# A change to a kernel

A Trainium2 kernel in raw Bass. Each change is traced through the code before it is run; then its result is given, and at the end why.

## The inputs

From the reference program:

~~~python
D_MODEL = 1024
BATCH = 1
SEQ = 256
DEPTH = 2
GRID_W = 64
NA_HEADS = 8
NA_HEAD_DIM = 64
NA_WIDTH = NA_HEADS * NA_HEAD_DIM
NA_ROWS = 8
NA_COLS = 16
Q_BLOCK_COLS = 16
KEY_BAND_COLS = Q_BLOCK_COLS + NA_COLS
N_COL_BLOCKS = GRID_W // Q_BLOCK_COLS
F_GROUPS = 4
F_GROUP_DIM = 128
F_WIDTH = F_GROUPS * F_GROUP_DIM
IN_COLS = 3 * NA_WIDTH + F_WIDTH + 2 * D_MODEL
D_FF = 2816
RMS_EPS = 1e-6
HEAD_DIM = 64
ROT_DIM = HEAD_DIM // 4
ROPE_THETA = 500000.0
NORM_EPS = 1e-6
Q_BLOCK = 128
SB_HEADS = 4
NSA_HEADS = 8
NSA_GROUPS = 2
NSA_HPG = NSA_HEADS // NSA_GROUPS
NSA_CMP_LEN = 32
NSA_CMP_STRIDE = 16
NSA_CMP_HIDDEN = 2 * HEAD_DIM
NSA_SEL_LEN = 64
NSA_SEL_N = 16
NSA_WINDOW = 512
NSA_FORCED_SCORE = 1.0e4
DSA_HEADS = 4
DSA_IDX_HEADS = 8
DSA_IDX_DIM = 32
DSA_IDX_ROT = DSA_IDX_DIM // 4
DSA_TOPK = 256
SB_W = SB_HEADS * HEAD_DIM
NSA_QW = NSA_HEADS * HEAD_DIM
NSA_KVW = NSA_GROUPS * HEAD_DIM
DSA_QW = DSA_HEADS * HEAD_DIM
D_IN = sum(IN_WIDTHS)
def setup_inputs(seed=0):
    out = dict(first_inputs(seed))
    for name, value in second_inputs(seed + 1).items():
        if name != "x":
            out[name + "_2"] = value
    return out
def setup_inputs(seed=0):
    import zlib
    import numpy as np
    out = dict(_drawn_inputs(seed))
    spreads = {}
    factors = {'ffn1_norm_2': 3.031,
     'nsa_q_norm_2': 8.0,
     'nsa_k_norm_2': 8.0,
     'dsa_q_norm_2': 8.0,
     'dsa_k_norm_2': 8.0,
     'ffn2_norm_2': 4.496}
    for name, (base, spread) in spreads.items():
        noise = np.random.default_rng([zlib.crc32(name.encode()), seed]).standard_normal(out[name].shape)
        drawn = base * np.exp(spread * noise) if base else spread * noise
        out[name] = jnp.asarray(drawn.astype(out[name].dtype))
    for name, factor in factors.items():
        out[name] = (out[name] * factor).astype(out[name].dtype)
    return out
~~~

## The kernel

This version passes the check below. Parts that the changes do not touch are left out, as marked.

~~~python
from contextlib import ExitStack
import numpy as np
from concourse import mybir
F32 = mybir.dt.float32
F32R = mybir.dt.float32r
ACT = mybir.ActivationFunctionType
ALU = mybir.AluOpType
AX = mybir.AxisListType
P = 128
D = 1024
KD = D // P
T = 256
TT = T // P
DFF = 2816
# ... lines 15 to 25 left out
GRID_W, NA_ROWS, NA_COLS = 64, 8, 16
# ... lines 27 to 29 left out
SB_HEADS, NSA_HEADS, NSA_GROUPS, DSA_HEADS = 4, 8, 2, 4
IDX_HEADS, IDX_DIM, TOPK = 8, 32, 64
# ... lines 32 to 36 left out
class Stream:
# ... lines 38 to 51 left out
        at = slice(0, 2 * CH) if part == 0 else slice(2 * CH, SLOT)
# ... lines 53 to 67 left out
    def round_hi(self, act, part, base, slot, by=1, behind=2):
# ... lines 69 to 73 left out
    def round_half(self, act, base, slot, c, done, came=None):
# ... lines 75 to 80 left out
        at = slice(c * CH, (c + 1) * CH)
# ... lines 82 to 85 left out
    def rest(self, eng, part, slot, parity):
        eng.wait_ge(self.hi_done[part], slot + 1)
        eng.wait_ge(self.split[part], slot + 2)
        eng.tensor_tensor(
            self.lo[part][:, parity], self.raw[part][:, parity],
            self.hi[part][:, parity].bitcast(F32), ALU.subtract).then_inc(self.split[part], 1)
    def rest_half(self, eng, slot, parity, c, came, count, done):
        eng.wait_ge(came, count)
        eng.wait_ge(self.split[0], slot + 2)
        at = slice(c * CH, (c + 1) * CH)
        eng.tensor_tensor(
            self.lo[0][:, parity, at], self.raw[0][:, parity, at],
            self.hi[0][:, parity, at].bitcast(F32), ALU.subtract).then_inc(done, 1)
    def first_load(self, sp, piece, came):
        at = slice(piece * HALF, (piece + 1) * HALF)
        sp.dma_start(self.raw[0][:, 0, at], self.dram[0][:, at]).then_inc(came, 16)
    def second_load(self, sp, c, came):
        at = slice(c * CH, (c + 1) * CH)
# ... lines 104 to 106 left out
        at = slice(piece * HALF, (piece + 1) * HALF)
        self.nc.scalar.copy(self.hi[0][:, 0, at], self.raw[0][:, 0, at]).then_inc(done, 1)
    def first_lo(self, dve, piece, came, count, done):
        dve.wait_ge(came, count)
        at = slice(piece * HALF, (piece + 1) * HALF)
        dve.tensor_tensor(
            self.lo[0][:, 0, at], self.raw[0][:, 0, at],
            self.hi[0][:, 0, at].bitcast(F32), ALU.subtract).then_inc(done, 1)
# ... lines 115 to 117 left out
    def chunk(self, pe, base, slot, c):
        part = c // 2
        if c != 1:
            pe.wait_ge(self.split[part], base + slot + 3)
        return self.parts(slot, c)
    def parts(self, slot, c):
        part = c // 2
        at = slice((c % 2) * CH, (c % 2) * CH + CH)
# ... lines 126 to 131 left out
    def early_lo(self, dve, base, slot, done):
        dve.wait_ge(self.hi_done[0], base + slot + 1)
        dve.tensor_tensor(
            self.lo[0][:, 1 - slot % 2], self.raw[0][:, slot % 2],
            self.hi[0][:, 1 - slot % 2].bitcast(F32), ALU.subtract).then_inc(done, 1)
    def unsplit(self, pe, base, slot, c):
        part, parity = c // 2, slot % 2
        if c != 1:
            pe.wait_ge(self.loaded[part][parity], 8 * (base + slot - parity) + 16)
        at = slice((c % 2) * CH, (c % 2) * CH + CH)
        return self.raw[part][:, parity, at]
    def taken(self, last, c):
        last.then_inc(self.used[c // 2], 1)
# ... lines 145 to 151 left out
def masked_scores(nc, out, neg_max, scores, bias, scale):
    return nc.vector.tensor_tensor_reduce(out, scores, bias, scale, 3.0e38, ALU.add, ALU.min,
                                          neg_max)
class Marks:
    def __init__(self, sem, prefix, totals, before=None):
# ... lines 157 to 162 left out
    def inc(self, instruction, name):
        self.made[name] += 1
        instruction.then_inc(self.sem[name], 1)
    def need(self, eng, layer, name, k):
        eng.wait_ge(self.sem[name], self.first[name] + layer * self.totals[name] + k)
    def after(self, eng, name):
        eng.wait_ge(self.sem[name], self.first[name] + self.made[name])
# ... lines 170 to 207 left out
    s.py = [ps(f"ps_y{i}", [P, HALF], F32) for i in range(4)]
    s.pa = [ps(f"ps_aux{i}", [P, HALF], F32) for i in range(2)]
# ... lines 210 to 242 left out
    at = (c0 % 2) * T
# ... lines 244 to 251 left out
def root(s, n):
# ... lines 253 to 255 left out
        for j, bias in ((0, s.eps[:, 0:1]), (1, s.eps_square)):
# ... lines 257 to 261 left out
    else:
        nc.scalar.activation(s.rms[:, 0:TT], s.py[0][:, 0:TT], ACT.Sqrt, bias=s.eps[:, 0:1],
                             scale=1.0 / D).then_inc(s.rms_ready, 1)
def first_norm_rows(s, n):
# ... lines 266 to 268 left out
    s.nc.scalar.copy(s.first_rows, s.py[3][:, 0:T]).then_inc(s.rbc_ready, 1)
def joint_gains(s):
# ... lines 271 to 274 left out
    nc.vector.tensor_tensor(s.joint_weights[:, :, 1], s.fgain[:], s.fgain[:],
                            ALU.mult).then_inc(s.joint_ready, 1)
    dve.wait_ge(s.joint_ready, 1)
    nc.vector.tensor_scalar(s.joint_weights[:, :, 1], s.joint_weights[:, :, 1], EPS, None, ALU.add)
    nc.vector.tensor_tensor(s.gains[X2], s.fgain[:], s.par2_all[:, 0, 0:KD],
                            ALU.mult).then_inc(s.joint_ready, 1)
def rescale(s, n, k0, k1):
    dve = s.nc.vector
    dve.wait_ge(s.rbc_ready, spread_count(n) + 1)
    for k in range(k0, k1):
        s.nc.vector.scalar_tensor_tensor(s.x[:, k], s.x[:, k], s.fgain[:, k:k + 1],
                                         s.first_rows, ALU.mult, ALU.mult).then_inc(s.rescaled, 1)
def lead_scalar(s, w, base, slot0, n):
# ... lines 288 to 298 left out
    for k in range(KD):
        act.wait_ge(s.x_ready, NS * n + SUM_OF[k] + 1)
        nc.scalar.activation(s.xh[:, k], s.x[:, k], ACT.Copy,
                             scale=g[:, k:k + 1]).then_inc(s.xh_ready, 1)
        if k % 2 == 1:
            squares(s, n, k // 2)
def first_scalar(s, w):
    nc, act = s.nc, s.nc.scalar
    g = s.gains[0]
    def xh(k):
        act.wait_ge(s.x_came[k // 2], 16)
        nc.scalar.activation(s.xh[:, k], s.x[:, k], ACT.Copy,
                             scale=g[:, k:k + 1]).then_inc(s.xh_ready, 1)
# ... lines 312 to 330 left out
    base, slot, c, factor = came
# ... lines 332 to 339 left out
def enter(s, w, n, came):
# ... lines 341 to 346 left out
    def low(k):
        dve.wait_ge(s.xh_ready, KD * n + k + 1)
        nc.vector.scalar_tensor_tensor(s.xl[:, k], s.x[:, k], g[:, k:k + 1],
                                       s.xh[:, k].bitcast(F32), ALU.mult, ALU.subtract).then_inc(
# ... lines 351 to 362 left out
def first_enter(s, w):
    nc, dve = s.nc, s.nc.vector
    g = s.gains[0]
    def low(k):
        dve.wait_ge(s.xh_ready, k + 1)
        nc.vector.scalar_tensor_tensor(s.xl[:, k], s.x[:, k], g[:, k:k + 1],
                                       s.xh[:, k].bitcast(F32), ALU.mult, ALU.subtract).then_inc(
# ... lines 370 to 403 left out
def inverse(s, n):
    s.nc.vector.wait_ge(s.rms_ready, n + 1)
    width = 2 * TT if n == X2 else TT
    s.nc.vector.reciprocal(s.rcol[:, 0:width], s.rms[:, 0:width]).then_inc(s.rcol_ready, 1)
    s.nc.vector.wait_ge(s.rcol_ready, n + 1)
    s.nc.vector.tensor_copy(s.rcol_hi[:, 0:width], s.rcol[:, 0:width]).then_inc(s.rcol_rounded, 1)
    s.nc.vector.wait_ge(s.rcol_rounded, n + 1)
    s.nc.vector.tensor_tensor(s.rcol_lo[:, 0:width], s.rcol[:, 0:width],
                              s.rcol_hi[:, 0:width].bitcast(F32),
                              ALU.subtract).then_inc(s.rcol_split, 1)
def inverse_rows(s, n):
    s.nc.vector.wait_ge(s.rows_done, spread_count(n))
    s.nc.vector.tensor_copy(s.rbc[:], s.py[1][:, 0:T]).then_inc(s.rbc_ready, 1)
# ... lines 417 to 438 left out
def column_rows(s, bank, first):
    for i in range(TT):
        toks = bank[:, i * P:(i + 1) * P]
        col = slice(first + i, first + i + 1)
        s.nc.tensor.matmul(toks, s.rcol_lo[:, col].to_broadcast([P, P]), s.ident_r[:],
                           start=True, stop=False)
        last = s.nc.tensor.matmul(toks, s.rcol_hi[:, col].to_broadcast([P, P]), s.ident_r[:],
                                  start=False, stop=True)
# ... lines 447 to 464 left out
    last = nc.tensor.matmul(bank[:, 0:T], lo[:, cols], s.xh[:, k], start=False, stop=False)
    if k > 0:
        last = by_hi()
    return last
def both_high(s, bank, part, k, stop=False):
    return s.nc.tensor.matmul(bank[:], part[0][:, k * P:(k + 1) * P],
                              s.xlh[:, k].rearrange("p j t -> p (j t)"), start=k == 0, stop=stop)
def high_low(s, bank, part, k, stop=True):
# ... lines 473 to 483 left out
def ffn_up(s, w, base, slot):
    pe = s.nc.tensor
    gate, bank = w.parts(slot, 0), s.pj[slot % 2]
# ... lines 487 to 492 left out
        last = s.nc.tensor.matmul(bank[:, 0:T], gate[1][:, k * P:(k + 1) * P], s.xh[:, k],
                                  start=False, stop=k == KD - 1)
    w.taken(last, 0)
    up, bank = w.parts(slot, 1), s.pa[slot % 2]
# ... lines 497 to 500 left out
        last = s.nc.tensor.matmul(bank[:, 0:T], up[1][:, k * P:(k + 1) * P], s.xh[:, k],
                                  start=False, stop=k == KD - 1)
# ... lines 503 to 510 left out
        for bank, part in three:
# ... lines 512 to 516 left out
        for bank, part in three:
# ... lines 518 to 522 left out
        for bank, part in three:
# ... lines 524 to 526 left out
        last = high_low(s, s.pj[1], gate1, k)
# ... lines 528 to 556 left out
        last = high_low(s, s.pa[1], up1, k)
# ... lines 558 to 585 left out
    for pair in (4, 6):
# ... lines 587 to 599 left out
        last = low(s.pj[1], gate1, k)
# ... lines 601 to 609 left out
        last = low(s.pa[1], up1, k)
    w.taken(last, 1)
def ffn_down(s, w, base, slot, h_count, stop=False):
# ... lines 613 to 618 left out
        last = product(nc, y_region(s, c, c + 1), (hi[:, cols], lo[:, cols]),
                       (s.hh[:, par], s.hl[:, par]), False, stop and c % 2 == 1)
# ... lines 621 to 643 left out
        last = nc.tensor.matmul(y_region(s, c, c + 1), lo[:, c * P:(c + 1) * P], s.hh[:, par],
                                start=False, stop=False)
# ... lines 646 to 663 left out
        at = s.act[:, slot % 2]
# ... lines 665 to 683 left out
def ffn_vector(s, w, base, slot0, n, f, came):
# ... lines 685 to 691 left out
    def scale_gate(before, k, rows):
        p = k % 2
        dve.wait_ge(s.gate_added, c0 + before + k + 1)
        nc.vector.tensor_tensor(s.act[:, p], s.act[:, p], rows, ALU.mult).then_inc(
# ... lines 696 to 701 left out
    def scale_up(before, k, rows):
        p = k % 2
        dve.wait_ge(s.up_added, c0 + before + k + 1)
        nc.vector.tensor_tensor(s.hid[:, p], s.hid[:, p], rows, ALU.mult).then_inc(s.up_scaled, 1)
    def hidden(before, k):
# ... lines 707 to 709 left out
        nc.vector.tensor_tensor(s.hid[:, p], s.act[:, p], s.hid[:, p],
                                ALU.mult).then_inc(s.hid_done, 1)
# ... lines 712 to 714 left out
        nc.vector.tensor_tensor(s.hl[:, p], s.hid[:, p], s.hh[:, p].bitcast(F32),
                                ALU.subtract).then_inc(s.h_ready, 1)
# ... lines 717 to 778 left out
def normed_vector(s, mark, g, n, between=None):
    nc, dve = s.nc, s.nc.vector
    dve.wait_ge(s.rbc_ready, spread_count(n))
    def scale(p):
# ... lines 783 to 802 left out
def normed_scalar(s, mark, layer, p0=0, p1=KD // 2):
# ... lines 804 to 811 left out
MIX1_TOTALS = dict(
    v_ready=2, u_ready=2, q_hi=4, q_ready=4, k_hi=4, k_ready=4, dft1_done=4, dft1_ready=4, dft2_done=4,
    dft_hi=4, dft_ready=4, gate_ready=16, scores_done=JOBS1, biased=JOBS1,
    exp_ready=2 * JOBS1, inv_sum=JOBS1, probs_ready=JOBS1, probsT_done=JOBS1,
    probsT_ready=JOBS1, pv_done=JOBS1, o_hi=JOBS1, o_ready=JOBS1, sigmoid_ready=16, gated=8,
# ... lines 817 to 832 left out
    m.oh = sb("m1_attn_hi", [P, PAIRS, T], F32R)
    m.ol = sb("m1_attn_lo", [P, PAIRS, T], F32R)
    m.gate = s.over
    m.bias = sb("m1_rel_bias", [P, TT, NA_HEADS, T], F32)
    m.sc = sb("m1_scores", [P, 2, 2, T], F32)
    m.pT = sb("m1_probsT", [P, 2, 4, P], F32)
    m.nmax = sb("m1_neg_max", [P, 2, 2], F32)
    m.sum = sb("m1_exp_sum", [P, 2, 2], F32)
    m.inv = sb("m1_inv_exp_sum", [P, 2, 2], F32)
# ... lines 842 to 844 left out
def project(s, w, base, slot0, q, out, xn=None, between=None):
    nc, pe = s.nc, s.nc.tensor
    slot, c = slot0 + q // 3, q % 3
# ... lines 848 to 854 left out
        part = hi[:, k * P:(k + 1) * P]
# ... lines 856 to 862 left out
        last = nc.tensor.matmul(out, lo[:, k * P:(k + 1) * P], s.nh[:, k], start=False,
                                stop=k == KD - 1)
    w.taken(last, c)
def wide_part(s, w, base, slot0, q0, j, banks, xh, xl, n=None):
# ... lines 867 to 877 left out
def project_wide(s, w, base, slot0, q0, banks, xn=None):
# ... lines 879 to 900 left out
def mix1_tensor(s, m, mark, w, base, slot0, n, layer):
    nc, pe = s.nc, s.nc.tensor
    def need(name, k):
        mark.need(pe, layer, name, k)
# ... lines 905 to 936 left out
    def scores(job):
        pair, i = divmod(job, TT)
        if job >= 1:
            need("biased", job)
        toks = slice(i * P, (i + 1) * P)
        for q, k in ((m.qh, m.kl), (m.ql, m.kh), (m.qh, m.kh)):
            for e in range(2):
                rows = slice(e * DH, (e + 1) * DH)
                last = nc.tensor.matmul(s.py[e][:, 0:T], q[rows, pair, toks], k[rows, pair],
                                        start=k is m.kl, stop=q is m.qh and k is m.kh)
        mark.inc(last, "scores_done")
    def gate(idx):
        if idx >= 2:
            need("gate_ready", idx - 1)
        project(s, w, base, slot0, Q_GATE + idx, s.pj[idx % 2][:, 0:T])
    def turn(job):
        b = job % 2
        need("probs_ready", job + 1)
        if job >= 2:
            need("probsT_ready", job - 1)
        else:
            need("dft_ready", job + 1)
        for e in range(2):
            for kc in range(TT):
                last = nc.tensor.transpose(s.py[2 + b][:, (e * 2 + kc) * P:(e * 2 + kc + 1) * P],
                                           m.sc[:, b, e, kc * P:(kc + 1) * P], s.ident[:])
        mark.inc(last, "probsT_done")
    def values(job):
        pair, b = job // TT, job % 2
        need("probsT_ready", job + 1)
        if job >= 2:
            need("o_ready", job - 1)
        elif job == 0:
            need("dft_ready", 4)
        for e in range(2):
            head = 2 * pair + e
            for kc in range(TT):
                last = nc.tensor.matmul(s.pa[b][e * DH:(e + 1) * DH, 0:P],
                                        m.v[:, kc, head * DH:(head + 1) * DH],
                                        m.pT[:, b, e * 2 + kc], start=kc == 0, stop=kc == TT - 1)
        mark.inc(last, "pv_done")
    def branch(c, j):
        q = Q_Y + c
        hi, lo = w.chunk(pe, base, slot0 + q // 3, q % 3)
        h_, l_ = ((m.oh, m.ol), (m.fh, m.fl))[j]
        for k in range(PAIRS):
            if c == 0 and j == 0:
                need("o_ready", TT * (k + 1))
            cols = slice((j * PAIRS + k) * P, (j * PAIRS + k + 1) * P)
            last = product(nc, s.pj[c % 2][:, j * T:(j + 1) * T], (hi[:, cols], lo[:, cols]),
                           (h_[:, k], l_[:, k]), k == 0, k == PAIRS - 1)
        if j == 0:
            w.taken(last, q % 3)
# ... lines 990 to 992 left out
    for job in range(JOBS1):
# ... lines 994 to 1013 left out
def mix1_scalar(s, m, mark, w, base, slot0, n, layer):
    nc, act = s.nc, s.nc.scalar
    def need(name, k):
        mark.need(act, layer, name, k)
# ... lines 1018 to 1034 left out
    for i in range(TT):
        mark.inc(nc.scalar.activation(m.u[:, i], s.py[2 + i][:], ACT.Copy,
                                      scale=s.rcol[:, i:i + 1]), "u_ready")
# ... lines 1038 to 1047 left out
    def gate(idx):
        q = Q_GATE + idx
        feed(q)
        w.wait_taken(act, base, slot0 + q // 3, q % 3)
        mark.inc(nc.scalar.copy(m.gate[:, idx // 2, idx % 2], s.pj[idx % 2][:, 0:T]), "gate_ready")
    def sigmoid(c):
        for j in range(2):
            need("gate_ready", 2 * c + j + 1)
            col = 3 * KD + j * KD + c
            mark.inc(nc.scalar.activation(m.gate[:, c, j], m.gate[:, c, j], ACT.Sigmoid,
                                          bias=s.par1_all[:, layer, col:col + 1]),
                     "sigmoid_ready")
    def exponent(job):
        need("biased", job + 1)
        b = job % 2
        for e in range(2):
            mark.inc(nc.scalar.activation(m.sc[:, b, e], m.sc[:, b, e], ACT.Exp, scale=-1.0,
                                          bias=m.nmax[:, b, e:e + 1],
                                          accum_out=m.sum[:, b, e:e + 1]), "exp_ready")
    for job in range(JOBS1 + 1):
# ... lines 1068 to 1093 left out
def mix1_vector(s, m, mark, w, base, slot0, n, layer):
    nc, dve = s.nc, s.nc.vector
    def need(name, k):
        mark.need(dve, layer, name, k)
# ... lines 1098 to 1134 left out
    for job in range(JOBS1 + 2):
        b = job % 2
        if job < JOBS1:
            pair, i = divmod(job, TT)
# ... lines 1139 to 1156 left out
        if job >= 2:
# ... lines 1158 to 1160 left out
            oh, ol = m.oh[:, (job - 2) // TT, toks], m.ol[:, (job - 2) // TT, toks]
            mark.inc(nc.vector.tensor_copy(oh, s.pa[b][:, 0:P]), "o_hi")
# ... lines 1163 to 1167 left out
    def gated(c):
# ... lines 1169 to 1187 left out
        for part, slot in MERGE1_LOWS.get(c, ()):
# ... lines 1189 to 1197 left out
GATES = 3 * KD
P2_SBQ, P2_WIDE, P2_CMP, P2_REST, P2_G0, P2_Y = 0, 4, 20, 24, 26, 50
P2_GATE = list(range(P2_G0, P2_Y))
# ... lines 1201 to 1204 left out
NG = NSA_HEADS + DSA_HEADS + 2 * NSA_GROUPS + 1
NORM_W = NG * DH
ZN_DV, ZN_NVW = NORM_W, NORM_W + DH
ZN_W = ZN_NVW + NSA_GROUPS * DH
ZI_IK, ZI_IW, ZI_GATE, ZI_NVS, ZI_DK = 256, 288, 296, 320, 448
NQ_W, ROT = NSA_HEADS * DH, DH // 4
KD_AT = (NSA_HEADS + DSA_HEADS) * DH
NKV = 2 * NSA_GROUPS + 1
SBW = T + P
REPLACED = -3.0e38
NSA_JOBS = [(p, i, br) for p in range(NSA_HEADS // 2) for i in range(TT) for br in (1, 2)]
DSA_JOBS = [(p, i, 3) for p in range(DSA_HEADS // 2) for i in range(TT)]
JOBS = NSA_JOBS + DSA_JOBS
GROUPS = [(p, i) for p in range((NSA_HEADS + DSA_HEADS) // 2) for i in range(TT)]
# ... lines 1219 to 1242 stand in the diff
    xg_done=1, xb_ready=1, gate_ready=24, hid_ready=2,
    part_ready=1, sum_done=1, silu_exp=1, cmp2_done=1, kc_raw=1, square_ready=4, ms_ready=2, root_ready=2, vec_step=64,
    iq_turned=1, iqd_ready=1, k_turned=1, q_turned=1, k_ready=1, kc_dup=1, iqT_done=1, ikT_done=1,
    iqT_ready=1, ikT_ready=1, qT_done=3, qT_ready=3, kT_done=3, kT_ready=3, kcT_done=1,
    kcT_ready=1, vbd_ready=1, gate_exp=1, gate_sig=1, idx_done=2, relu_ready=8, acc_ready=16,
    dbias_ready=2, cs_done=1, cs_ready=1, cexp_ready=1, cp_ready=1, pcT_done=1, pcT_ready=1,
    scores_done=20, biased=20, exp_ready=40, inv_sum=20,
    probs_ready=20, probsT_done=20, probsT_ready=20, pv_done=20, o_hi=12, o_ready=12,
    sigmoid_ready=KD + 1, gated=16, summed=16, m_hi=8, m_ready=8, xn_raw=4, xn_hi=4, xn_ready=4)
PAR2 = NORM_W + DH + 2 * DH + 2 * (CMP_LEN // 2)
def mix2_state(sb, s):
# ... lines 1254 to 1261 left out
    oh = sb("m2_attn_hi", [P, 8, T], F32R)
    ol = sb("m2_attn_lo", [P, 8, T], F32R)
# ... lines 1264 to 1270 left out
    m.oh = oh
    m.ol = ol
# ... lines 1273 to 1287 left out
    m.gate = ([s.squares[:].rearrange("p i d -> p (i d)")[:, g * T:] for g in range(8)]
             + [s.over[:].rearrange("p k j t -> p (k j t)")[:, g * T:] for g in range(16)])
    m.part = s.act[:, 0]
# ... lines 1291 to 1299 left out
    m.turn = [m.qT[:, j] for j in range(4)]
# ... lines 1301 to 1303 left out
    m.scs = (sc[:, 0], sc[:, 1], zv[:, 0])
    m.dbias = s.act
    m.m8 = sb("m2_top8", [P, 8], F32)
    m.iws = sb("m2_index_w", [P, TT, IDX_HEADS], F32)
    m.gsig = sb("m2_branch_gates", [P, TT, 3 * NSA_HEADS], F32)
    m.cs = sk[:, 1].rearrange("p (i h c) -> p i h c", i=TT, c=CB)
    m.cmx = sb("m2_cmp_max", [P, 2, TT * NSA_HEADS], F32)
    m.nmax = sb("m2_neg_max", [P, 2, 2], F32)
    m.sum = sb("m2_exp_sum", [P, 2, 2], F32)
    m.inv = sb("m2_inv_exp_sum", [P, 2, 2], F32)
# ... lines 1314 to 1316 left out
    m.causal = sb("m2_causal", [P, TT, T], F32)
# ... lines 1318 to 1325 left out
def mix2_tensor(s, m, mark, w, base, slot0, n, layer):
    nc, pe = s.nc, s.nc.tensor
    def need(name, k):
        mark.need(pe, layer, name, k)
    def gate(g, between=None):
        if g < 2:
            need("dm_ready", 3 + g)
        else:
            need("gate_ready", g - 1)
        if g == 0:
            need("ikT_ready", 1)
        project(s, w, base, slot0, P2_GATE[g], s.pj[g % 2][:, 0:T], between=between)
# ... lines 1338 to 1351 left out
        sp, bank = m.sw[:, h % 2], s.pj[h % 2]
# ... lines 1353 to 1388 left out
        last = raw_part(k0, k, s.pa[0])
# ... lines 1390 to 1402 left out
    for a in range(2):
        for g in range(NSA_GROUPS):
            at = T + (a * NSA_GROUPS + g) * DH
            for i in range(TT):
                for e in range(2):
                    col = (a * NSA_GROUPS + g) * P + i * DH
# ... lines 1409 to 1421 left out
        slot, c = slot0 + q // 3, q % 3
# ... lines 1423 to 1446 left out
        last = nc.tensor.transpose(s.pj[0][:, i * P:(i + 1) * P],
                                   m.ikdup[:, i].rearrange("p e d -> p (e d)"), s.ident[:])
# ... lines 1449 to 1457 left out
    width = ZN_W - NORM_W
# ... lines 1459 to 1477 left out
    def index(i):
        kw = (i + 1) * P
# ... lines 1480 to 1507 left out
    def turn_queries():
        need("q_turned", 1)
        for c3, bank in enumerate((3, 0, 1)):
# ... lines 1511 to 1514 left out
            for cc in range(2):
                c = 2 * c3 + cc
                for i in range(TT):
                    last = nc.tensor.transpose(s.py[bank][:, cc * T + i * P:cc * T + (i + 1) * P],
                                               m.zn[:, i, c * P:(c + 1) * P], s.ident[:])
            mark.inc(last, "qT_done")
    gate(3, turn_queries)
# ... lines 1522 to 1525 left out
    for i in range(TT):
        for p in range(NSA_HEADS // 2):
            last = nc.tensor.matmul(s.pa[0][:, i * P + p * 2 * CB:i * P + (p + 1) * 2 * CB],
                                    m.qT[:, p, i * P:(i + 1) * P],
                                    m.kcbd[:, p // 2].rearrange("p e c -> p (e c)"))
    mark.inc(last, "cs_done")
    need("kT_ready", 3)
    need("qT_ready", 3)
# ... lines 1534 to 1549 stand in the diff
            last = nc.tensor.transpose(s.pa[0][:, i * P:(i + 1) * P],
                                       m.cs[:, i].rearrange("p h c -> p (h c)"), s.ident[:])
        mark.inc(last, "pcT_done")
    def values(job0):
        pair = job0 // 2
        if pair == 0:
            need("cs_ready", 1)
            need("pcT_ready", 1)
        else:
            need("o_ready", pair)
        for job in (job0, job0 + 1):
            p, i, br = JOBS[job]
            out = out_bank(s, job0)[:, (job % 2 if br == 3 else 0) * P:][:, 0:P]
            if br == 1:
                nc.tensor.matmul(out, m.vbd[:, 2 * p:2 * p + 2].rearrange("p h d -> p (h d)"),
                                 m.pcT[:, i * P:(i + 1) * P], start=True, stop=False)
            need("probsT_ready", job + 1)
            for e in range(2):
                for kc in range(i + 1):
                    v = {1: m.zi[:, kc, ZI_NVS + p // 2 * DH:][:, 0:DH],
                         2: m.zn[:, kc, ZN_NVW + p // 2 * DH:][:, 0:DH],
                         3: m.zn[:, kc, ZN_DV:ZN_DV + DH]}[br]
                    last = nc.tensor.matmul(out[e * DH:(e + 1) * DH], v,
                                            m.pT[:, job % 2, e * (i + 1) + kc],
                                            start=br == 3 and kc == 0, stop=kc == i and br != 1)
            mark.inc(last, "pv_done")
# ... lines 1576 to 1582 stand in the diff
            rows = slice(e * DH, (e + 1) * DH)
# ... lines 1584 to 1612 stand in the diff
                   else s.pa[c % 2][:, 0:T])
# ... lines 1614 to 1620 stand in the diff
    fed = [6]
    def need(name, k):
        mark.need(act, layer, name, k)
    def chunk(q, wait=True):
        while fed[0] <= q:
            part, slot = (1, fed[0] // 3 + 1) if fed[0] % 3 == 0 else (0, fed[0] // 3 + 2)
            if fed[0] % 3 == 2 and slot == REST_SLOT:
                w.early_hi(act, base, slot0 + slot)
            elif fed[0] % 3 != 1 and (part, slot) not in UNSPLIT:
                w.round_hi(act, part, base, slot0 + slot, 1 + UNSPLIT_AFTER.get((part, slot), 0),
                           1 if (part, slot) == (0, REST_SLOT + 1) else 2)
            fed[0] += 1
        if wait:
            w.wait_taken(act, base, slot0 + q // 3, q % 3)
    def gate_out(g):
        q = P2_GATE[g]
        w.wait_taken(act, base, slot0 + q // 3, q % 3)
        mark.inc(nc.scalar.copy(m.gate[g][:, 0:T], s.pj[g % 2][:, 0:T]), "gate_ready")
    def gate(g):
        chunk(P2_GATE[g], False)
        gate_out(g)
    def wide(b, dests):
# ... lines 1643 to 1646 left out
        for i in range(TT):
            bank = s.py[2 * (b % 2) + i]
            if b == 0:
                mark.inc(nc.scalar.activation(dests[i], bank[:], ACT.Copy,
                                              scale=s.rcol[:, i:i + 1]), "wide_ready")
# ... lines 1652 to 1734 left out
    for c3, bank in enumerate((3, 0, 1)):
        if c3 == 2:
            w.wait_taken(act, base, slot0 + P2_GATE[3] // 3, P2_GATE[3] % 3)
            mark.inc(nc.scalar.copy(m.gate[3][:, 0:T], s.pj[1][:, 0:T]), "gate_ready")
        need("qT_done", c3 + 1)
        mark.inc(nc.scalar.copy(m.qT[:, 2 * c3:2 * c3 + 2].rearrange("p a t -> p (a t)"),
                                s.py[bank][:]), "qT_ready")
    chunk(P2_GATE[3], False)
    need("cs_ready", 1)
    mark.inc(nc.scalar.activation(m.cs[:], m.cs[:], ACT.Exp), "cexp_ready")
    def sigmoids(c):
        need("gate_ready", 3 * c + 3)
        for g, width in ((3 * c, 3),) if c != 2 else ((6, 2), (8, 1)):
            at = m.gate[g][:, 0:width * T]
            mark.inc(nc.scalar.activation(at, at, ACT.Sigmoid), "sigmoid_ready")
    def turned(job):
        if job >= 2:
            need("pv_done", job - 1)
# ... lines 1753 to 1779 stand in the diff
    for c in range(KD):
        need("summed", 2 * c + 2)
        mark.inc(nc.scalar.copy(s.nh[:, c], m.m[c]), "m_hi")
        if c + 2 < KD:
            sigmoids(c + 2)
        if c in MERGE2_CASTS:
# ... lines 1786 to 1788 left out
def mix2_vector(s, m, mark, w, base, slot0, n, layer):
    nc, dve = s.nc, s.nc.vector
    def need(name, k):
        mark.need(dve, layer, name, k)
    def step(ins):
        mark.inc(ins, "vec_step")
        mark.after(dve, "vec_step")
    def after(name):
        mark.after(dve, name)
# ... lines 1798 to 1813 left out
    for j, slot, c in ((1, 1, 0), (0, 0, 2)):
# ... lines 1815 to 1852 left out
    def turn(x, half, cos, sin, name, bufs):
        shape = list(x.shape[:-1]) + [half]
        x1, x2 = x[..., 0:half], x[..., half:2 * half]
        size = 1
        for dim in shape[1:]:
            size *= dim
        t = []
        for buf in bufs:
            flat = buf[:, 0:size]
            t.append(flat.rearrange("p (i g f) -> p i g f", i=shape[1], f=half) if len(shape) == 4
                     else flat)
        for out, a, table in ((t[0], x1, cos), (t[1], x2, sin), (t[2], x2, cos), (t[3], x1, sin)):
            last = nc.vector.tensor_tensor(out, a, table.to_broadcast(shape), ALU.mult)
        step(last)
        nc.vector.tensor_tensor(x1, t[0], t[1], ALU.subtract)
        mark.inc(nc.vector.tensor_tensor(x2, t[2], t[3], ALU.add), name)
# ... lines 1869 to 1873 left out
        shape = [P, TT, h1 - h0, width]
# ... lines 1875 to 1892 left out
    for at, g in ((KD_AT, gq), (keys, gdq), (last_key, gq)):
        n_heads = 4 if at == KD_AT else 1
        k = m.par[:, at:at + n_heads * DH].rearrange("p (g f) -> p g f", f=DH)[:, :, ROT:DH]
        last = nc.vector.tensor_tensor(
            k, k, g.rearrange("p (g f) -> p g f", g=1)[:, :, ROT:DH].to_broadcast(
                [P, n_heads, DH - ROT]), ALU.mult)
# ... lines 1899 to 1952 left out
    def accumulate(i, h):
        kw = (i + 1) * P
# ... lines 1955 to 1957 left out
        at = cq * kw + (0 if i else e % 2 * T)
# ... lines 1959 to 1985 left out
    qscale = m.stat[:, 1].rearrange("p (i g) -> p i g", i=TT)
# ... lines 1987 to 2001 left out
        last = nc.vector.tensor_copy(m.kcbd[rows, :, e],
                                     s.pa[1][rows, 0:2 * CB].rearrange("p (g c) -> p g c", c=CB))
# ... lines 2004 to 2006 left out
    def sort_round(i, r):
        kw = (i + 1) * P
        acc, work, causal = m.acc[:, i, 0:kw], m.work[:, i, 0:kw], m.causal[:, i, 0:kw]
# ... lines 2010 to 2029 left out
    step(nc.vector.tensor_tensor(
        m.cs[:], m.cmask[:].rearrange("p i (h c) -> p i h c", h=1).to_broadcast(
            [P, TT, NSA_HEADS, CB]), m.cs[:], ALU.subtract))
    def over_keys(x):
        return x.rearrange("p (n c) -> p n c", c=1).to_broadcast([P, TT * NSA_HEADS, CB])
    step(nc.vector.tensor_reduce(m.cmx[:, 0], cs, AX.X, ALU.max))
    step(nc.vector.tensor_scalar(m.cmx[:, 0], m.cmx[:, 0], 0.1 * MASKED, None, ALU.max))
    mark.inc(nc.vector.tensor_tensor(cs, cs, over_keys(m.cmx[:, 0]), ALU.subtract), "cs_ready")
    def compressed():
        need("cexp_ready", 1)
        step(nc.vector.tensor_reduce(m.cmx[:, 1], cs, AX.X, ALU.add))
        step(nc.vector.tensor_scalar(m.cmx[:, 1], m.cmx[:, 1], 1e-30, None, ALU.max))
        step(nc.vector.reciprocal(m.cmx[:, 1], m.cmx[:, 1]))
        after("gate_sig")
        g0 = m.gsig[:].rearrange("p i (h r) -> p i h r", r=3)[:, :, :, 0]
# ... lines 2045 to 2106 stand in the diff
        need("m_hi", c + 1)
        mark.inc(nc.vector.tensor_tensor(s.nl[:, c], m.m[c], s.nh[:, c].bitcast(F32),
                                         ALU.subtract), "m_ready")
    low(0, 18)
    for c in range(KD):
# ... lines 2112 to 2114 left out
        mark.inc(nc.vector.tensor_tensor(m.gy[:, b].rearrange("p j t -> p (j t)"), m.gate[g][:, 0:2 * T],
                                         s.pj[b][:], ALU.mult), "gated")
        mark.inc(nc.vector.tensor_tensor(m.gz[:, b, 0], m.gate[g + 2][:, 0:T], s.pa[b][:, 0:T],
                                         ALU.mult), "gated")
        need("gated", 2 * c + 1)
# ... lines 2120 to 2125 left out
        for part, slot in MERGE2_LOWS.get(c, ()):
# ... lines 2127 to 2144 left out
def build(nc, a):
    with ExitStack() as ctx:
# ... lines 2147 to 2192 left out
        def _(sp):
# ... lines 2194 to 2203 left out
            for layer in range(LAYERS):
# ... lines 2205 to 2208 left out
                sp.dma_start(m1.bias[:], a["rel_bias"][layer]).then_inc(s.mixer_loaded, 16)
# ... lines 2210 to 2302 left out
def ffn_chunks(w_in, w_out):
    gate, up, down = columns(w_in[:, :DFF]), columns(w_in[:, DFF:]), row_chunks(w_out)
# ... lines 2305 to 2314 left out
def relative_bias(rpb):
# ... lines 2316 to 2318 left out
    inside = (c[None, :] >= start[:, None]) & (c[None, :] < start[:, None] + NA_COLS)
# ... lines 2320 to 2332 left out
def mix2_chunks(w_in, w_gate, w1, br_a, br_b, br_c, w_out):
# ... lines 2334 to 2338 left out
    rest = cat(dv, nvw)
    width = rest.shape[1]
    rest = rest.reshape(2, 4, P, width).transpose(0, 2, 1, 3).reshape(2, P, 4 * width)
# ... lines 2342 to 2353 left out
def rope_table(pos, rot):
    inv = np.float32(500000.0) ** (-np.arange(0, rot, 2, dtype=np.float32) / np.float32(rot))
    ang = pos.astype(np.float32)[:, None] * inv[None, :]
    return np.stack([np.cos(ang), np.sin(ang)], axis=1)
def block2_constants():
# ... lines 2359 to 2366 left out
    return dict(
        causal=tiles(mask(t[None, :] <= t[:, None])),
# ... lines 2369 to 2390 left out
    for n, chunk in enumerate(chunks):
# ... lines 2392 to 2416 left out
~~~

## The check

Each version is built for the chip and then run in the instruction-level simulator with its race detector on. The run must end, and the outputs must be finite and agree with the reference within bounds. A version can fail by a data race, a semaphore race, a deadlock, NaN or inf, wrong values, a read of memory that it has not written, or a refusal by the build. The simulator fills memory that was never written with NaN and refuses most reads of bytes that still belong to an earlier tile.

## Change 1, to the kernel above

~~~diff
--- before.py
+++ after.py
@@ -1219,24 +1219,20 @@
 def job_group(job):
     p, i, br = JOBS[job]
     return (p + (NSA_HEADS // 2 if br == 3 else 0)) * TT + i
-VALUES_AT = {(job | 1) + 2 if job < len(JOBS) - 2 else len(JOBS): job for job in range(0, len(JOBS), 2)}
-LAST_STEP = len(JOBS)
+TWOS = len(JOBS) // 2
 def score_bank(s, job, e):
-    pair = ((s.py[0], s.py[1]), (s.py[3], s.pa[1]))[job % 2]
-    return pair[e][:, 0:(JOBS[job][1] + 1) * P]
+    at = job % 2 * T
+    return s.py[e][:, at:at + (JOBS[job][1] + 1) * P]
 def out_bank(s, job):
     return s.pa[job // (len(JOBS) - 2)]
-GATE_AT = dict(zip(list(range(18)) + [19, 20], range(4, GATES)))
-TURN_LAG = 2
+LOOP_GATE = GATES - len(JOBS)
 MERGE2_CASTS = {0: (1, 18), 1: (0, 19), 3: (1, 19), 4: (0, 20), 5: (1, 20), 6: (0, 21), 7: (1, 21)}
 MERGE2_LOWS = {2: ((1, 18),), 3: ((0, 19),), 6: ((1, 19), (0, 20))}
 MERGED_LOWS = {1: 0, 2: 1, 5: 2, 7: 3}
-PCT_AT = 2
-GATE_SPLIT = len(JOBS) - 2
-SORT_AT = sorted([*range(1, 16), 9])
-BACK_AT = {1: 10, **{step + 2: P2_GATE[g] // 3 + 1 for step, g in GATE_AT.items()
-                     if P2_GATE[g] % 3 == 2}}
-FRONT_AT = {step + 1: slot + 1 for step, slot in BACK_AT.items()}
+SORTS = (1, 2, 2, 2, 3, 2, 2, 2)
+def lows_before(two):
+    last = P2_GATE[LOOP_GATE] + 2 * two + 3
+    return [(q % 3 // 2, q // 3) for q in (last - 1, last) if q % 3 != 1]
 MIX2_TOTALS = dict(
     sk_ready=2, wide_ready=10, z_done=4, zm_ready=4, abs_ready=4, e_ready=4,
     l_ready=4, sp_ready=4, d_done=4, dm_ready=4, w_ready=4, osb_done=2, osb_hi=2, osb_ready=2,
@@ -1534,16 +1530,14 @@
     def turn(job):
         i = JOBS[job][1]
         need("probs_ready", job + 1)
-        if job >= 1:
-            need("probsT_ready", job)
+        if job >= 2:
+            need("probsT_ready", job - 1)
         for e in range(2):
             for kc in range(i + 1):
                 j = e * (i + 1) + kc
-                last = nc.tensor.transpose(s.py[2][:, j * P:(j + 1) * P],
+                last = nc.tensor.transpose(s.py[2 + job % 2][:, j * P:(j + 1) * P],
                                            m.scs[job % 3][:, j * P:(j + 1) * P], s.ident[:])
         mark.inc(last, "probsT_done")
-    def turn_last():
-        turn(len(JOBS) - 1)
     def turn_compressed():
         need("cp_ready", 1)
         for i in range(TT):
@@ -1576,7 +1570,7 @@
     def scores(job):
         p, i, br = JOBS[job]
         if job >= 2:
-            need("biased", job - 1)
+            need("biased", job - job % 2)
         kv = {1: p // 2, 2: NSA_GROUPS + p // 2, 3: NKV - 1}[br]
         qc = p + (NSA_HEADS // 2 if br == 3 else 0)
         for e in range(2):
@@ -1584,29 +1578,10 @@
             last = nc.tensor.matmul(score_bank(s, job, e), m.qT[rows, qc, i * P:(i + 1) * P],
                                     m.kbd[rows, kv, e, 0:(i + 1) * P])
         mark.inc(last, "scores_done")
-    def turn_before_last():
-        turn(len(JOBS) - 1 - TURN_LAG)
-    inside = {PCT_AT: turn_compressed, GATE_SPLIT: turn_before_last, LAST_STEP: turn_last}
-    for step in range(LAST_STEP + 1):
-        if step % 2 == 0 and step < len(JOBS):
-            scores(step)
-            scores(step + 1)
-        if step >= TURN_LAG and step != len(JOBS) - 1:
-            turn(step - TURN_LAG)
-        if step == GATE_SPLIT:
-            gate(GATE_AT[step + 1], inside[step])
-        elif step in GATE_AT and step != GATE_SPLIT + 1:
-            gate(GATE_AT[step], inside.get(step))
-        if step in VALUES_AT:
-            values(VALUES_AT[step])
-    for c in range(KD):
+    def branch(c, ks):
         q = P2_Y + c
-        if c < 2:
-            need("gate_ready", GATES - 1 + c)
-        else:
-            need("gated", 2 * (c - 1))
         hi, lo = w.chunk(pe, base, slot0 + q // 3, q % 3)
-        for k in range(8):
+        for k in ks:
             if c == 0 and k >= 2:
                 need("o_ready", {6: 11, 7: 12}.get(k, 2 * (k - 1)))
             out = (s.pj[c % 2][:, 0:T] if k < 2 else s.pj[c % 2][:, T:2 * T] if k < 6
@@ -1614,7 +1589,33 @@
             cols = slice(k * P, (k + 1) * P)
             last = product(nc, out, (hi[:, cols], lo[:, cols]), (m.oh[:, k], m.ol[:, k]),
                            k in (0, 2, 6), k in (1, 5, 7))
-        w.taken(last, q % 3)
+        if ks[-1] == 7:
+            w.taken(last, q % 3)
+    for two in range(TWOS):
+        if two >= 2:
+            values(2 * two - 4)
+        scores(2 * two)
+        scores(2 * two + 1)
+        if two >= 1:
+            turn(2 * two - 2)
+            turn(2 * two - 1)
+        if two == 1:
+            turn_compressed()
+        gate(LOOP_GATE + 2 * two)
+        gate(LOOP_GATE + 2 * two + 1)
+    values(2 * TWOS - 4)
+    turn(2 * TWOS - 2)
+    turn(2 * TWOS - 1)
+    need("gate_ready", GATES - 1)
+    branch(0, range(6))
+    values(2 * TWOS - 2)
+    need("gate_ready", GATES)
+    branch(1, range(6))
+    branch(0, (6, 7))
+    branch(1, (6, 7))
+    for c in range(2, KD):
+        need("gated", 2 * (c - 1))
+        branch(c, range(8))
     project_out(s, s.nh, s.nl, w, base, slot0, P2_O, mark, layer)
 def mix2_scalar(s, m, mark, w, base, slot0, n, layer):
     nc, act = s.nc, s.nc.scalar
@@ -1753,27 +1754,26 @@
         b, width = job % 2, 2 * (JOBS[job][1] + 1)
         need("probsT_done", job + 1)
         mark.inc(nc.scalar.copy(m.pT[:, b, 0:width].rearrange("p j q -> p (j q)"),
-                                s.py[2][:, 0:width * P]), "probsT_ready")
-    for step in range(LAST_STEP + TURN_LAG):
-        if step == PCT_AT + 1:
+                                s.py[2 + b][:, 0:width * P]), "probsT_ready")
+    def exponents(job):
+        b, kw = job % 2, (JOBS[job][1] + 1) * P
+        need("biased", job + 1)
+        for e in range(2):
+            at = m.scs[job % 3][:, e * kw:(e + 1) * kw]
+            mark.inc(nc.scalar.activation(at, at, ACT.Exp, scale=-1.0, bias=m.nmax[:, b, e:e + 1],
+                                          accum_out=m.sum[:, b, e:e + 1]), "exp_ready")
+    for two in range(TWOS + 1):
+        if two >= 1:
+            turned(2 * two - 2)
+            turned(2 * two - 1)
+        if two == 1:
             need("pcT_done", 1)
             mark.inc(nc.scalar.copy(m.pcT[:], s.pa[0][:, 0:T]), "pcT_ready")
-        if TURN_LAG <= step <= LAST_STEP:
-            turned(step - TURN_LAG)
-        if step == LAST_STEP:
-            chunk(P2_GATE[GATE_AT[step - 1]], False)
-            turned(len(JOBS) - 1)
-        if step < len(JOBS):
-            b, kw = step % 2, (JOBS[step][1] + 1) * P
-            need("biased", step + 1)
-            for e in range(2):
-                at = m.scs[step % 3][:, e * kw:(e + 1) * kw]
-                mark.inc(nc.scalar.activation(at, at, ACT.Exp, scale=-1.0, bias=m.nmax[:, b, e:e + 1],
-                                              accum_out=m.sum[:, b, e:e + 1]), "exp_ready")
-        if step == len(JOBS) - 1:
-            gate_out(GATE_AT[step])
-        elif step in GATE_AT:
-            gate(GATE_AT[step])
+        if two < TWOS:
+            exponents(2 * two)
+            exponents(2 * two + 1)
+            gate(LOOP_GATE + 2 * two)
+            gate(LOOP_GATE + 2 * two + 1)
     w.round_hi(act, 0, base, slot0 + 18)
     sigmoids(0)
     sigmoids(1)
@@ -2045,62 +2045,64 @@
         mx = m.cmx[:, 1].rearrange("p (i h) -> p i h", i=TT)
         step(nc.vector.tensor_tensor(mx, mx, g0, ALU.mult))
         mark.inc(nc.vector.tensor_tensor(cs, cs, over_keys(m.cmx[:, 1]), ALU.mult), "cp_ready")
-    assert len(SORT_AT) == TT * (TOPK // 8) and SORT_AT[-1] < len(NSA_JOBS)
-    for step_at in range(LAST_STEP + 3):
-        if step_at < len(JOBS):
-            job = step_at
-            p, i, br = JOBS[job]
-            b, kw = job % 2, (i + 1) * P
-            if job == len(NSA_JOBS):
-                after("dbias_ready")
-            need("scores_done", job + 1)
-            if job >= 3:
-                need("probsT_done", job - 2)
-            bias = (m.dbias if br == 3 else m.causal)[:, i, 0:kw]
-            head = 2 * p + (NSA_HEADS if br == 3 else 0)
-            if job == 0:
-                after("acc_ready")
-            for e in range(2):
-                at = slice(e * kw, (e + 1) * kw)
-                last = masked_scores(nc, m.scs[job % 3][:, at], m.nmax[:, b, e:e + 1],
-                                     score_bank(s, job, e), bias, qscale[:, i, head + e:head + e + 1])
-            mark.inc(last, "biased")
-        if 1 <= step_at <= len(JOBS):
-            job = step_at - 1
-            p, i, br = JOBS[job]
-            b, kw = job % 2, (i + 1) * P
-            need("exp_ready", 2 * job + 2)
-            mark.inc(nc.vector.reciprocal(m.inv[:, b], m.sum[:, b]), "inv_sum")
-            after("inv_sum")
-            for e in range(2):
-                at = m.scs[job % 3][:, e * kw:(e + 1) * kw]
-                col = (2 * p + e) * 3 + br
-                last = nc.vector.tensor_scalar(
-                    at, at, m.inv[:, b, e:e + 1], None if br == 3 else m.gsig[:, i, col:col + 1],
-                    ALU.mult, ALU.bypass if br == 3 else ALU.mult)
-            mark.inc(last, "probs_ready")
-        if step_at == LAST_STEP:
-            w.rest(nc.vector, 1, base + slot0 + 17, 1)
-        if step_at - 1 in VALUES_AT:
-            job0 = VALUES_AT[step_at - 1]
-            bank = out_bank(s, job0)
-            need("pv_done", job0 + 2)
-            for g in range(job_group(job0), job_group(job0 + 1) + 1):
-                at = (slice(0, P), 2 + g // TT, slice((g % TT) * P, (g % TT + 1) * P))
-                out = bank[:, (g - job_group(job0)) * P:][:, 0:P]
-                mark.inc(nc.vector.tensor_copy(m.oh[at], out), "o_hi")
-                after("o_hi")
-                mark.inc(nc.vector.tensor_tensor(m.ol[at], out, m.oh[at].bitcast(F32),
-                                                 ALU.subtract), "o_ready")
-        if step_at == 0:
+    def masked_job(job):
+        p, i, br = JOBS[job]
+        b, kw = job % 2, (i + 1) * P
+        need("scores_done", (job | 1) + 1)
+        if job >= 3:
+            need("probsT_done", job - 2)
+        bias = (m.dbias if br == 3 else m.causal)[:, i, 0:kw]
+        head = 2 * p + (NSA_HEADS if br == 3 else 0)
+        for e in range(2):
+            at = slice(e * kw, (e + 1) * kw)
+            last = masked_scores(nc, m.scs[job % 3][:, at], m.nmax[:, b, e:e + 1],
+                                 score_bank(s, job, e), bias, qscale[:, i, head + e:head + e + 1])
+        mark.inc(last, "biased")
+    def probs(job):
+        p, i, br = JOBS[job]
+        b, kw = job % 2, (i + 1) * P
+        need("exp_ready", 2 * job + 2)
+        mark.inc(nc.vector.reciprocal(m.inv[:, b], m.sum[:, b]), "inv_sum")
+        after("inv_sum")
+        for e in range(2):
+            at = m.scs[job % 3][:, e * kw:(e + 1) * kw]
+            col = (2 * p + e) * 3 + br
+            last = nc.vector.tensor_scalar(
+                at, at, m.inv[:, b, e:e + 1], None if br == 3 else m.gsig[:, i, col:col + 1],
+                ALU.mult, ALU.bypass if br == 3 else ALU.mult)
+        mark.inc(last, "probs_ready")
+    def outs(job0):
+        bank = out_bank(s, job0)
+        need("pv_done", job0 + 2)
+        for g in range(job_group(job0), job_group(job0 + 1) + 1):
+            at = (slice(0, P), 2 + g // TT, slice((g % TT) * P, (g % TT + 1) * P))
+            out = bank[:, (g - job_group(job0)) * P:][:, 0:P]
+            mark.inc(nc.vector.tensor_copy(m.oh[at], out), "o_hi")
+            after("o_hi")
+            mark.inc(nc.vector.tensor_tensor(m.ol[at], out, m.oh[at].bitcast(F32),
+                                             ALU.subtract), "o_ready")
+    assert sum(SORTS) == TT * (TOPK // 8) and 2 * len(SORTS) <= len(NSA_JOBS)
+    for two in range(TWOS):
+        if two == 0:
+            after("acc_ready")
+        if 2 * two == len(NSA_JOBS):
+            after("dbias_ready")
+        masked_job(2 * two)
+        masked_job(2 * two + 1)
+        if two >= 2:
+            outs(2 * two - 4)
+        if two == 0:
             compressed()
-        for r, at_step in enumerate(SORT_AT):
-            if at_step == step_at:
+        if two < len(SORTS):
+            for r in range(sum(SORTS[:two]), sum(SORTS[:two + 1])):
                 sort_round(*divmod(r, TOPK // 8))
-        if step_at in BACK_AT:
-            w.rest(nc.vector, 1, base + slot0 + BACK_AT[step_at], BACK_AT[step_at] % 2)
-        if step_at in FRONT_AT:
-            w.rest(nc.vector, 0, base + slot0 + FRONT_AT[step_at], FRONT_AT[step_at] % 2)
+        probs(2 * two)
+        probs(2 * two + 1)
+        for part, slot in lows_before(two):
+            w.rest(nc.vector, part, base + slot0 + slot, slot % 2)
+    outs(2 * TWOS - 4)
+    w.rest(nc.vector, 1, base + slot0 + 17, 1)
+    outs(2 * TWOS - 2)
     def low(part, slot):
         w.rest(nc.vector, part, base + slot0 + slot, slot % 2)
     def merged_low(c):
~~~

### Trace

1. Diff inventory.
 - Constants: `TWOS`, `LOOP_GATE`, `SORTS` and `lows_before` replace the step tables. `score_bank` becomes a half of `s.py[e]`.
 - Tensor: `turn` alternates `py[2]`/`py[3]`. The waits in `turn` and `scores` change, the loop runs by twos, and the first two merge chunks are split through `branch`.
 - Scalar: `turned` reads `py[2 + b]`, and the loop goes by twos.
 - Vector: `masked_job`, `probs`, `outs`, with sorts and `w.rest` calls re-placed.

2. Constants. There are 16 NSA and 4 DSA jobs, so `TWOS` = 10. `GATES = 3 * KD` = 24, so `LOOP_GATE` = 4, and the loop issues gates 4..23; 4 + 2*9 + 1 = 23. `SORTS` sums to 1+2+2+2+3+2+2+2 = 16 = TT * 8, and 2*8 <= 16, so the assert holds.

3. Score banks. Both jobs of a two now lie in `py[0]` and `py[1]`, at columns 0 and 256. Can Vector read a bank while the PE still writes its other half? `need("scores_done", (job | 1) + 1)` waits for 2 at jobs 0 and 1, 4 at jobs 2 and 3, 20 at jobs 18 and 19, so both halves are finished. In reverse, `need("biased", job - job % 2)` gives 2 for jobs 2 and 3, and 18 for jobs 18 and 19, so both readers are done. Each score is one complete matmul pair on distinct banks. A start on the second half clears only written-bits, not data, as the Trainium skill's PSUM page says.
 Row tiles: e=0 uses rows 0-63 and always writes `py[0]`; e=1 uses rows 64-127 and always writes `py[1]`. Two row tiles never meet in one bank.

4. Turn banks. turn(0) uses `py[2]`, turn(1) `py[3]`, width at most 4*128 columns. turn(2) waits `probsT_ready` 1 (job 0 copied out), turn(19) waits 18 (job 17 copied). The first use of `py[3]` follows query transposes whose copy is covered by `need("qT_ready", 3)`. Scalar reads `py[2 + b]` with `b = job % 2`, matching.

5. Does the three-deep `scs` ring deadlock with Vector doing two masked jobs in a row? masked_job(2two+1) waits `probsT_done` 2two-1, which is turn(2two-2). At two=1, job 3 waits for turn(0). The PE issues scores(2), scores(3), then turn(0), which needs `probs_ready` 1 from Vector at two=0. No cycle. At two=9, job 19 needs turn(16), issued after scores(19) and needing probs(16) from two=8. Good.

6. Small statistics. `nmax[:, b]` is rewritten by job j after probs(j-2), which waited `exp_ready`, so its Scalar reader is done. `sum[:, b]` is rewritten by exponents(j) after `biased`; the reciprocal of j-2 was awaited by `after("inv_sum")` before that masked job. Both orders are carried by semaphores.

7. Values and outputs. values(0) at two=2 waits `pcT_ready`. turn_compressed at two=1 needs `cp_ready`, from compressed() at Vector two=0; Scalar copies at two=1. Middle trip two=5: values(6), pair 3, needs `o_ready` 3, from outs(4) at Vector two=4, and `probsT_ready` 7 and 8, from turned(6), turned(7) at Scalar two=4. turned(8) at Scalar two=5 needs `pv_done` 7, which is job 6 in values(6), first on the PE at two=5. No cycle. outs(2two-4) waits both jobs' `pv_done`, and the next values() waits the `o_ready` of that outs, so `pa[0]` is never read while written.

8. Weight lows. `lows_before(two)` takes q = 32+2two and 33+2two. By hand: two=0 gives (1,10),(0,11); 1: (1,11); 2: (0,12); 3: (1,12),(0,13); 4: (1,13); 5: (0,14); 6: (1,14),(0,15); 7: (1,15); 8: (0,16); 9: (1,16),(0,17); then (1,17). Part 0 runs 11..17 and part 1 10..17 without gaps, the same sets as the removed `BACK_AT`/`FRONT_AT` with the extra 17. So `split[part] >= slot + 2` is met in order.
 Gates at two use q = 30+2two and 31+2two; lows from earlier trips reach 31+2two. Sufficient.

9. High parts behind those lows. In `chunk`, q%3==0 feeds part 1 slot q//3+1, and q%3==2 feeds part 0 slot q//3+2. rest(1,11) at two=1 needs q=30, gate 4, Scalar two=0. rest(0,13) at two=3 needs q=35, gate 9, two=2. rest(0,17) at two=9 needs q=47, gate 21, two=8. rest(1,17) needs q=48, gate 22, two=9. Could reloading raw close a cycle? The high of (1,12) at gate 7, two=1, follows rest(1,10) at two=0; (0,17) at two=8 follows rest(0,15) at two=6. The body of `round_hi` is left out, but these orders leave no circle visible.

10. Tail on the PE. values(16) needs `o_ready` 8, from outs(14) at Vector two=9, fed by values(14) at PE two=9. turn(18) and turn(19) need probs from two=9. Scalar's last trip then runs turned(18), needing `pv_done` 17, already issued. `branch(0, range(6))` needs `gate_ready` 23 (gate 22 out of `pj[0]`), the low (1,16), and `o_ready` up to 8. values(18) needs `o_ready` 9, from outs(16), which precedes rest(1,17). It writes `pa[1]`, no longer a score bank. `gate_ready` 24 frees `pj[1]` for branch 1, whose low (0,17) exists.

11. Does splitting the chunks break banks or counts? k=6,7 write `pa[c % 2]`. For c=0, waits 11 and 12 follow outs(16), the reader of `pa[0]`. For c=1, `pa[1]` was read by outs(18); `o_ready` 12, awaited at c=0 k=7, finishes it. Accumulation groups begin at k 0, 2, 6 and close at 1, 5, 7, so no group is left open across the split. `w.taken` fires once per chunk at `ks[-1] == 7`; chunk 50 is part 1 and 51 part 0, so each `used` count stays ordered. MATMULs complete in program order by the TensorE page, so the late increment covers the early columns. c=2 then waits `gated` 2.

12. Moved sorts. `after("acc_ready")` precedes the first; the last is in two=7, before `after("dbias_ready")` at two=8. Back-to-back rounds already existed (step 9 twice, same i). The inner waits of `sort_round` are left out.
 masked_job(1) now runs ahead of compressed(), so it writes `scs[1]` before `cexp_ready`. Printed Scalar work between the query copies and that exponential touches only `qT`, `gate`, `cs` and weight highs. compressed() still awaits `gate_sig` before probs reads `gsig`.

13. Event totals stay: 20 scores, 40 exponents, 12 outputs, 24 gates. New operands are slices of existing PSUM and SBUF tensors, and no Vector instruction gains a second PSUM input.

14. Weighing. No fault was met. The riskiest new access is two jobs sharing the halves of `py[0]` and `py[1]`, closed by `need("scores_done", (job | 1) + 1)` and `need("biased", job - job % 2)`. Residual doubt lies in unseen aliases and the unseen part of the sort. The forecast is a pass.

Verdict before the run: it passes the check (chance of passing: 88 in 100).

### Result

The version passed the check. It also gave the right result on a Trainium2 chip.

## Why change 1 passed

A near version failed with a data race:

~~~text
PsumBankConflict: PSUM bank conflict (core 0): PE WRITE(ps_y0) and the earlier DVE READ(ps_y0) both use PSUM bank 2, partitions 0-31, and nothing orders them: the earlier instruction is DVE instruction #1634 and engine PE is only synchronized with DVE instructions through #1633.
[cut]
~~~

From that version to this one:

~~~diff
--- before.py
+++ after.py
@@ -1571,5 +1571,5 @@
         p, i, br = JOBS[job]
         if job >= 2:
-            need("biased", job - 1)
+            need("biased", job - job % 2)
         kv = {1: p // 2, 2: NSA_GROUPS + p // 2, 3: NKV - 1}[br]
         qc = p + (NSA_HEADS // 2 if br == 3 else 0)
~~~

The easiest place to break it is the reuse of `py[0]` and `py[1]`. `score_bank` now takes its half by `job % 2 * T`, so both jobs of a two share each bank, and the next two's first matmul writes a bank that both earlier jobs read.

The line that holds is `need("biased", job - job % 2)`. At job 2 it waits for 2, so the reads of jobs 0 and 1 are both done. The near version's `need("biased", job - 1)` asks only 1 there; at job 3 both forms give 2, so only even jobs differ. `biased` is incremented on the e=1 instruction of a job, so a wait for 1 leaves job 1's e=0 read of `py[0]` unordered. The message fits: PE writes `ps_y0`, is synchronized through #1633, and the open read is #1634. Likely that pair is an even job against the odd job before it; the message does not name the jobs.

The message names the bank and the partitions and no columns, and the Trainium skill's PSUM page says that accesses to disjoint columns of one bank and quadrant still collide. In the other direction, `need("scores_done", (job | 1) + 1)` keeps Vector out until both jobs are written. The chip result for this version was right; no chip run of the near version is shown.

The trace in hindsight. The forecast was right. Step 3 decided it: it worked out the wait as 2 for jobs 2 and 3 and 18 for jobs 18 and 19, and named both readers done; the near version, which differs only in the even-job value, failed, so that value is the one that matters.

Step 9 rested on the left-out body of `round_hi`, and step 12 on the left-out inner waits of `sort_round`. The passing run found no fault in either for this version; the right result on the chip agrees for that run.

To carry over. When two jobs are packed into the halves of one PSUM bank, check that the wait before the next write counts every earlier reader of the whole bank, not just the reader of the half being rewritten.
